# A change to a kernel

A Trainium2 kernel in raw Bass. Each change is traced through the code before it is run; then its result is given, and at the end why.

## The inputs

From the reference program:

~~~python
D_MODEL = 1024
BATCH = 1
SEQ = 512
DEPTH = 2
GRID_W = 64
CTX_LEN = 256
N_EVEN = (DEPTH + 1) // 2
N_ODD = DEPTH // 2
EPS = 1e-6
NA_HEADS = 8
NA_DH = 64
NA_W = NA_HEADS * NA_DH
NA_WIN_R = 8
NA_WIN_C = 16
DN_HEADS = 4
DN_DK = 128
DN_DV = 128
DN_QK_W = DN_HEADS * DN_DK
DN_W = DN_HEADS * DN_DV
DN_CONV_W = 2 * DN_QK_W + DN_W
DN_CONV = 5
DN_CHUNK = 64
MIX0_W = NA_W + DN_W
OFF_DN = 3 * NA_W
OFF_AB = OFF_DN + DN_CONV_W
OFF_Z = OFF_AB + 4 * DN_HEADS
IN0_W = OFF_Z + MIX0_W
HY_W = D_MODEL
HY_ORDER = 2
HY_DIRS = 2
HY_CONV = 3
HY_EMB = 33
HY_BANDS = (HY_EMB - 1) // 2
HY_FFN = 64
HY_TARGET = 1e-2
HY_DECAY_MIN = math.log(HY_TARGET) / 1.5
HY_DECAY_MAX = math.log(HY_TARGET) / 0.3
IN1_W = (HY_ORDER + 1) * HY_W + HY_W
N_MIXERS = 2
NORM_EPS = 1e-6
N_HEADS = 16
N_KV_HEADS = 4
HEAD_DIM = D_MODEL // N_HEADS
KV_GROUP = N_HEADS // N_KV_HEADS
Q_BLOCK = 128
ROPE_THETA = 10000.0
ROPE_PAIRS = HEAD_DIM // 4
RWKV_HEAD = 64
RWKV_HEADS = D_MODEL // RWKV_HEAD
def setup_inputs(seed=0):
    out = dict(first_inputs(seed))
    for name, value in second_inputs(seed + 1).items():
        if name != "x":
            out[name + "_2"] = value
    return out
def setup_inputs(seed=0):
    import zlib
    import numpy as np
    out = dict(_drawn_inputs(seed))
    spreads = {}
    factors = {'rwkv_k_k_2': 4.462, 'rwkv_ln_g_2': 4.603, 'rwkv_ln_b_2': 4.345}
    for name, (base, spread) in spreads.items():
        noise = np.random.default_rng([zlib.crc32(name.encode()), seed]).standard_normal(out[name].shape)
        drawn = base * np.exp(spread * noise) if base else spread * noise
        out[name] = jnp.asarray(drawn.astype(out[name].dtype))
    for name, factor in factors.items():
        out[name] = (out[name] * factor).astype(out[name].dtype)
    return out
~~~

## The kernel

This version passes the check below. Parts that the changes do not touch are left out, as marked.

~~~python
import math
from contextlib import ExitStack
import numpy as np
import concourse.bass as bass
from concourse import mybir
F32 = mybir.dt.float32
ALU = mybir.AluOpType
ACT = mybir.ActivationFunctionType
AX = mybir.AxisListType
ADD, SUB, MUL, MAX, MIN = ALU.add, ALU.subtract, ALU.mult, ALU.max, ALU.min
D = 1024
KT = 8
NX = 512
NC = 256
NT = NX + NC
RNG = ((0, NX), (NX, NC))
SLOT = 2048
NSLOT = 3
FF = 2816
FT = FF // 128
MEM = 49100
# ... lines 22 to 24 left out
    def up(self, *key, by=1):
        self.n += by
        self.count[key] = self.n
        if self.owner is not None:
            self.owner.last = (self.sem, self.n)
        return self.sem, by
    def at(self, *key):
        return self.sem, self.count.get(key, 0)
class Quiet:
    def then_inc(self, *_):
        return self
    def wait_ge(self, *_):
        return self
    def matmul(self, *_, **k):
        return self
    def transpose(self, *_, **k):
        return self
    def activation(self, *_, **k):
        return self
    def tensor_tensor(self, *_, **k):
        return self
    def tensor_scalar(self, *_, **k):
        return self
# ... lines 48 to 61 left out
    def dma_start(self, *_, **k):
        return self
# ... lines 64 to 66 left out
    def wait_ge(self, sem, value):
        assert value > 0 or isinstance(self.h, Quiet), (self.name, sem)
        if self.seen.get(id(sem), 0) < value:
            self.h.wait_ge(sem, value)
            self.seen[id(sem)] = value
class Core:
    def __init__(self, nc, es, ins):
        self.nc, self.es, self.ins = nc, es, ins
        self.mem = es.enter_context(nc.sbuf_tensor("mem", [128, MEM], F32))
        ps = es.enter_context(nc.psum_tensor("ps", [128, 8, 512], F32))
        self.ps = [ps[:, i, :] for i in range(8)]
# ... lines 78 to 82 left out
        self.pe, self.dve, self.act, self.pool, self.sp = (Eng(h, n) for h, n in zip(hs, ("pe", "dve", "act", "pool", "sp")))
        self.eng = {e.name: e for e in (self.pe, self.dve, self.act, self.pool, self.sp)}
        self.real, self.top = real, 0
        for s in self.sigs.values():
            s.n = 0
        self.wmem = self.alloc(NSLOT * SLOT)
        self.slots = [self.wmem[:, i * SLOT:(i + 1) * SLOT] for i in range(NSLOT)]
        self.ring = Ring(self, "slab", self.slots)
    def alloc(self, n):
        a = self.mem[:, self.top:self.top + n]
        self.top += n
        assert self.top <= MEM, self.top
        return a
    def a3(self, x, y):
        return self.alloc(x * y).rearrange("p (a b) -> p a b", b=y)
    def sig(self, name, owner=None):
        s = self.sigs.get(name)
        if s is None:
# ... lines 101 to 103 left out
    def fetch(self, view, src):
        self.ring.fetch(view, src)
    def take(self, view):
# ... lines 107 to 116 stand in the diff
                e.wait_ge(*last)
    def tail(self, *sizes):
        at, out = MEM - sum(sizes), []
        for n in sizes:
            out.append(self.mem[:, at:at + n])
            at += n
        return out
class Ring:
    def __init__(self, K, name, slots, tag=0):
        self.tag = tag
        self.K, self.name, self.slots, self.fetched, self.taken, self.spent_at = K, name, slots, 0, 0, {}
# ... lines 128 to 132 left out
    def lend(self, *holds):
        self.shift = -self.fetched % len(self.slots)
        for i, h in enumerate(holds):
            self.spent_at[self.fetched + i - len(self.slots)] = h
    def fetch(self, view, src):
        n, sp, m = self.fetched, self.K.sp, len(self.slots)
# ... lines 139 to 156 left out
        ins = e.h.matmul(out, l, r, start=(i == 0), stop=(i == n - 1))
# ... lines 158 to 167 left out
def run(*streams):
    for _ in weave(*streams):
        pass
# ... lines 171 to 214 left out
    P = np.zeros((128, 128))
# ... lines 216 to 229 left out
def C(K, n, j=None, w=128):
    o, n_ = CN[n]
    return K.cn[:, o:o + n_] if j is None else K.cn[:, o + j * w:o + (j + 1) * w]
def PVC(K, n, j=0, w=1):
    o, _ = PV[n]
    return K.pvt[:, o + j:o + j + w]
EPS6, EPS128, EPS64, EPSGN, ONE = range(5)
def E_(K, i):
    o, _ = CN["eps"]
    return K.cn[:, o + i:o + i + 1]
def vacant(K, b):
    for sig, key in K.busy.get(b, ()):
        K.pe.wait_ge(*sig.at(*key))
def slabs(cols, mslab=2):
    nm = cols[1] // 128
    return [(cols[0] + m * 128, m, min(mslab, nm - m)) for m in range(0, nm, mslab)]
def linear_pe(K, tag, cols, act, ranges, banks, ev, beside=None, across=0):
    pe, lin, i = K.pe, K.sig("lin", "pe"), 0
    if across:
        (r0, rn), = ranges
# ... lines 250 to 274 left out
def linear_sp(K, w, cols, beside=None, tiles=2, skip=0):
    for c, m, n in slabs(cols)[skip:]:
        K.fetch(kn(n * 128), wsrc(w, c, n * 128))
        for _ in range(tiles if beside else 0):
# ... lines 279 to 282 left out
        for ri, (r0, rn) in enumerate(ranges):
# ... lines 284 to 287 left out
def setup(K):
    K.busy = {}
    K.cn = K.alloc(_cnn)
    K.pvt = K.alloc(_pvn)
    K.xall = K.alloc(KT * NT)
    K.xt = K.xall[:, 0:KT * NX].rearrange("p (k n) -> p k n", n=NX)
    K.xc = K.xall[:, KT * NX:KT * NT].rearrange("p (k n) -> p k n", n=NC)
    rows = K.alloc(1024)
    K.rows, K.rowmem = [rows[:, 0:512], rows[:, 512:1024]], rows[:, 0:512]
    K.csmem, K.spare = K.alloc(512), K.alloc(1)
    K.cs = {n: K.csmem[:, j * 256:j * 256 + 256].rearrange("p (a b) -> p a b", b=32) for j, n in enumerate(("c", "c2"))}
    K.mv = {n: K.a3(nt, 2) for n, (_, nt, _) in MODS.items()}
    ld, gate, zero = K.sig("ld_const"), K.sig("gate", "act"), K.sig("cs_zero", "dve")
# ... lines 301 to 319 left out
def mod_stream(K, banks, bq, jobs, ring=None):
    ring = ring or K.ring
# ... lines 322 to 325 left out
    mm, turn = K.sig("mod_mm", "pe"), K.sig("mod_turn", "pe")
# ... lines 327 to 367 left out
        for i, _ in plan:
# ... lines 369 to 380 left out
def scales(K, name, i_sh, i_sc, g, o=None):
    mv, sc = K.mv[name], K.sig("scales", "dve")
    o = K.a3(8, 2) if o is None else o
    for i in (i_sh, i_sc):
        K.dve.wait_ge(*modulated(K, name, i))
    K.dve.h.tensor_scalar(o, mv[:, i_sc * 8:i_sc * 8 + 8, :], 1.0, None, ADD).then_inc(*sc.up(g, 0))
    K.dve.wait_ge(*sc.at(g, 0))
    K.dve.h.tensor_tensor(o, o, PVC(K, g, 0, 8).unsqueeze(2).broadcast_to([128, 8, 2]), MUL).then_inc(*sc.up(g, 1))
    return *scaled(K, name, i_sh, o), (sc, (g, 1))
class Norm:
    def __init__(self, K, tag, src, ranges, ready, sq, acc, rs, banks, gain=None):
        self.K, self.tag, self.src, self.ready, self.sq, self.acc, self.rsb, self.banks = K, tag, src, ready, sq, acc, rs, banks
# ... lines 393 to 407 left out
    def part(k, sq, acc, r0, rn):
        return (sq[k % 2] if k else acc)[:, r0:r0 + rn]
    def squares(self):
        K, tag, sqs, pl, part = self.K, self.tag, self.sqs, self.pl, self.part
# ... lines 412 to 423 left out
    def sums(self):
        K, tag, sqs, sm, pl, part = self.K, self.tag, self.sqs, self.sm, self.pl, self.part
# ... lines 426 to 436 left out
        R = self.sets()[:len(self.R)]
# ... lines 438 to 443 left out
        K, tag = self.K, self.tag
        K.act.h.activation(q, ss, ACT.Ln, bias=E_(K, EPS6), scale=1.0 / D).then_inc(*self.rs.up(tag, *name, 0))
        K.act.wait_ge(*self.rs.at(tag, *name, 0))
        K.act.h.activation(q, q, ACT.Exp, scale=-0.5).then_inc(*self.rs.up(tag, *name, 1))
    def chain(self):
        K, tag, V, ml, q, r = self.K, self.tag, self.K.dve, self.ml, self.gain[3], self.rsb
# ... lines 450 to 460 left out
        r0, rn = self.R[ri][1]
        return self.rsb[:, r0:r0 + rn]
    def apply(self, dst, post, late=()):
        return apply_norm(self.K, self.tag, self.src, dst, [x for _, x in self.R], self.factors, post, late)
def apply_norm(K, tag, src, dst, ranges, factors, post, late, first=0):
# ... lines 466 to 468 left out
    for ri, (r0, rn) in sorted(enumerate(ranges), key=lambda x: x[0] != first):
# ... lines 470 to 484 left out
def residual(K, tag, name, gi, cols, ranges, banks, beside=None, ready=None):
    lin, ev = K.sig("lin", "pe"), K.sig("res", "dve")
    K.dve.wait_ge(*modulated(K, name, gi))
    for i, m, ri, r0, rn, p in linear_tiles(K, cols, ranges, banks):
# ... lines 489 to 493 left out
        K.dve.h.scalar_tensor_tensor(out=x, in0=p, scalar=K.mv[name][:, gi * 8 + m, ri:ri + 1], in1=x, op0=MUL, op1=ADD).then_inc(*ev.up(tag, i))
# ... lines 495 to 498 left out
    def __init__(self, nt, nqt, q, keys, v, out, bias=None):
        self.nt, self.nqt, self.q, self.keys, self.v, self.out, self.bias = nt, nqt, q, keys, v, out, bias
def attention_memory(K):
    m = K.alloc(6144)
    S = [m[:, i * 768:i * 768 + 768] for i in range(4)]
    return {"all": m, "S": [S[0:2], S[2:4]], "pt": [m[:, 3072:4608], m[:, 4608:6144]],
            "st": [[K.alloc(2) for _ in range(2)] for _ in range(4)]}
def attend(K, tag, pairs, R, ready, bias_in=None):
    jobs = [(p, t) for p in range(len(pairs)) for t in range(pairs[p].nqt)]
    n = len(jobs)
    sc, tr, vl = K.sig("at_scores", "pe"), K.sig("at_turn", "pe"), K.sig("at_values", "pe")
# ... lines 510 to 512 left out
    of = lambda i: pairs[jobs[i][0]]
    groups = lambda i: (2 * of(i).nt + 3) // 4
    copier = lambda i, g: pd if g == groups(i) - 1 else pa
    before = [sum(groups(j) for j in range(i)) for i in range(n)]
    turned = lambda i, g: 4 + (before[i] + g) % 2
    def banks(i, o):
        return (2 * o, 2 * o + 1) if of(i).nt == 6 else (2 * (i % 2) + o,)
# ... lines 520 to 588 left out
        V = K.dve
# ... lines 590 to 615 left out
        A = K.act
# ... lines 617 to 644 left out
    first = [next(j for j in range(n) if jobs[j][0] == p) for p in range(len(pairs))]
# ... lines 646 to 648 left out
    I = K.ins
    mark0 = K.top
    K.id64 = K.alloc(64)
# ... lines 652 to 656 left out
    A, B = scaled(K, "e_mod_b", 0, o)
    loaded = lambda ri, k: (K.sig("ld_ctx" if ri else "ld_x"), (0,))
    mem = ot.rearrange("p k n -> p (k n)")
    n = Norm(K, "e", xt_ap(K), RNG, loaded, [mem[:, 0:768], mem[:, 768:1536]], mem[:, 1536:2304], mem[:, 2304:3072], (2, 4))
    m_pe, m_dve, m_sp = mod_stream(K, (0, 1), 3, mod_jobs(("e_mod_b", 0, 16)))
    steps = m_pe()
    n.squares()
    for _ in range(3):
# ... lines 665 to 671 left out
    mark1 = K.top
    neighbourhood(K, ht, hap, ot)
    K.fence()
    K.top = mark1
    deltanet(K, ht, hap, ot)
    K.fence()
    K.top = mark1
    n = even_out(K, hap, ot)
    K.fence()
    K.top = mark0
    return n
def neighbourhood(K, ht, hap, ot):
    I, W = K.ins, K.ins["e_w_in"]
    qT, kT, vt = K.a3(4, NX), K.a3(4, NT), K.a3(6, 512)
    R = attention_memory(K)
    bias = [[K.alloc(1024).rearrange("p (a b) -> p a b", b=512) for _ in range(2)] for _ in range(2)]
# ... lines 688 to 710 left out
        for i, m, ri, r0, rn, p in linear_tiles(K, (0, 512), RNG[:1], ALL):
# ... lines 712 to 714 left out
        for i, m, ri, r0, rn, p in linear_tiles(K, (512, 512), RNG, ALL):
# ... lines 716 to 745 left out
    at_pe, at_dve, at_act, at_pool, first = attend(K, "na", pairs, R, [(ea, ("nk", 7)), (ev, ("nv", 11))], lambda p, o: (bad, (p, o)))
# ... lines 747 to 787 left out
    I, W = K.ins, K.ins["e_w_in"]
# ... lines 789 to 797 left out
    K.top = mark2
    delta_scan(K, ot, hap, qT, kT, kt, vt, G, BE, GC, EGC, E2, EGL)
def delta_inputs(K, ht, hap, qT, kT, kt, vt):
    W = K.ins["e_w_in"]
# ... lines 802 to 812 left out
    banks = (0, 1, 2, 3)
# ... lines 814 to 822 left out
    def turn(j):
        for g, (g0, w) in enumerate(((0, 4), (4, 2))):
            b = 6 + g
            vacant(K, b)
            sig, key = ready(j)
            K.pe.wait_ge(*sig.at(*key))
            for i in range(w):
                ins = K.pe.h.transpose(K.ps[b][:, i * 128:(i + 1) * 128], src(j)[:, (g0 + i) * 128:(g0 + i + 1) * 128], C(K, "ident"))
            ins.then_inc(*tr.up(j, g))
            K.busy[b] = [(tok, (j, g))]
    def sums(j):
        for ri, (r0, rn) in enumerate(ranges(j)):
# ... lines 835 to 919 left out
    W = K.ins["e_w_in"]
# ... lines 921 to 928 left out
        K.busy[4] = [(dv, ("ab",))]
# ... lines 930 to 941 left out
        K.act.h.activation(T2, T2, ACT.Exp, scale=-1.0).then_inc(*va.up("exp"))
        K.act.wait_ge(*va.at("exp"))
        K.act.h.activation(T2, T2, ACT.Ln, bias=E_(K, ONE)).then_inc(*va.up("ln"))
# ... lines 945 to 951 left out
        V = K.dve
# ... lines 953 to 961 left out
        V.h.tensor_tensor(T1, T1, T2, ADD).then_inc(*dv.up("sp"))
# ... lines 963 to 977 left out
def delta_scan(K, ot, hap, qT, kT, kt, vt, G, BE, GC, EGC, E2, EGL):
    first = K.ring.fetched
    held = K.ring.slots[K.ring.slot(first + 2)]
    own = [[m[:, i * 256:(i + 1) * 256] for i in range(7)] for m in (held, K.alloc(1792))]
    RI = [{"U": w[0], "T": w[1], "P": w[2], "Lm": w[3:5]} for w in own]
# ... lines 983 to 987 left out
    S = K.rows
# ... lines 989 to 995 left out
    on = lambda e: slice(64 * e, 64 * e + 64)
    part = lambda ap, r, c: h3(ap)[on(r), :, on(c)]
# ... lines 998 to 1010 left out
        K.busy[a] = [(ux, (d, i, "x"))] + ([(ex, (d, i, "qs"))] if x else [])
# ... lines 1012 to 1015 left out
        K.busy[b] = [(ux, (d, i, "L"))]
# ... lines 1017 to 1027 left out
        s, q, U, T, P = 1 - d, d, RI[d]["U"], RI[d]["T"], RI[d]["P"]
# ... lines 1029 to 1031 left out
        K.busy[c] = [(inv.cp, (inv.key, "T", 6))]
# ... lines 1033 to 1039 left out
        K.busy[a] = [(inv.cp, (inv.key, "P", 6))]
# ... lines 1041 to 1067 left out
        kk = p[3 * d + 1]
        for e in range(2):
            K.dve.h.tensor_tensor(m3(Lc[d])[on(e)], part(kk, e, e), part(em[d], e, e), MUL).then_inc(*ux.up(d, i, "L", e))
        K.dve.h.tensor_tensor(m3(Lo[d])[on(s)], part(kk, s, q), part(em[d], s, q), MUL).then_inc(*ux.up(d, i, "L"))
# ... lines 1072 to 1467 left out
def long_convolutions(K, ht, yo, F, Fi, Fh, h2, xs, sq, hap, lf):
    I, wi = K.ins, K.ins["o_w_in"]
    G, Y = K.a3(8, 512), K.a3(8, 512)
# ... lines 1471 to 1800 left out
def seven_banks(order, n):
    bank = [{} for _ in range(n)]
    for q, (i, p) in enumerate(order):
        bank[i][p] = q % 8
    return bank
# ... lines 1806 to 1849 left out
def ffn(K, l, ranges, norm):
# ... lines 1851 to 1863 left out
    A, B, tsc = scales(K, name, 3, 4, f"n2g{l}")
# ... lines 1865 to 1880 left out
    def hidden_operand(c):
        def operand(n, j):
            if n in (1, 2, 3):
                K.pe.wait_ge(*hid.at(tag, c, j, {1: "11", 2: "21", 3: "22"}[n]))
            else:
                K.pe.wait_ge(*tp.at(tag, c, j, n))
            return hd[n][:, j, :]
# ... lines 1888 to 1893 left out
    order = seven_order(len(plan))
    bank = seven_banks(order, len(plan))
    units = []
    for i, (kind, c, j, m) in enumerate(plan):
        kt, operand = (j, hidden_operand(c)) if kind == "d" else (4, up_operand)
# ... lines 1899 to 1967 left out
    def sp():
        rows = lambda c, n: wd[c * 1024:c * 1024 + n * 256, :]
# ... lines 1970 to 1987 left out
def attention(K, nx, nc):
    I = K.ins
    mark1 = K.top
# ... lines 1991 to 1994 left out
    lr = [K.sig("ld_cos"), K.sig("ld_sin")]
    for s, dst, src in zip(lr, (cos, sin), ("cosT", "sinT")):
        K.act.h.dma_start(dst, I[src]).then_inc(*s.up(by=16))
    ax = K.a3(8, 2)
    A, B, tsc = scales(K, "mod_b0", 0, 1, "n1g0", ax)
    sc, g = tsc[0], PVC(K, "fin_g", 0, 8).unsqueeze(2)
# ... lines 2001 to 2013 left out
    R = attention_memory(K)
# ... lines 2015 to 2033 left out
    mem = {"S": [K.alloc(2048) for _ in range(2)], "p1": [four[0][3], four[1][3]], "u2": four[2][3], "u3": four[3][3]}
# ... lines 2035 to 2063 left out
def attention_inputs(K, ht, qT, kT, vt, cos, sin, lr, hap):
    I = K.ins
    sq, rs, bb, cc = ([K.alloc(512) for _ in range(2)] for _ in range(4))
    lin, sm, rp = K.sig("lin", "pe"), K.sig("qk_sum", "pe"), K.sig("qk_rope", "pe")
    va, vc, rt, rc, ra = K.sig("qk_sq", "act"), K.sig("qk_nrm", "dve"), K.sig("qk_rot", "dve"), K.sig("qk_cos", "pool"), K.sig("qk_add", "pool")
# ... lines 2069 to 2145 left out
    def pool():
        K.pool.wait_ge(*lr[0].at())
        for i in range(1, n, 2):
            K.pool.wait_ge(*vc.at(i))
            if i >= 4:
                K.pool.wait_ge(*ra.at(i - 4))
# ... lines 2152 to 2154 left out
            K.pool.h.tensor_tensor(dst(i), dst(i), cc[i // 2 % 2], ADD).then_inc(*ra.up(i))
# ... lines 2156 to 2159 left out
    linear_sp(K, I["wq"], (0, 1024))
    linear_sp(K, I["wk"], (0, 256))
    K.fetch(kn(256), wsrc(I["wv"], 0, 256))
# ... lines 2163 to 2165 left out
BUF = 2432
def rwkv(K, norm):
    mark0 = K.top
    hw, ha, hg = K.alloc(NT), K.alloc(NT), K.alloc(NX)
    id64 = K.alloc(64)
# ... lines 2171 to 2184 stand in the diff
    linear_pe(K, "ro", (0, 1024), ready, RNG[:1], ALL, res)
    wo = slabs((0, 1024))
    K.fetch(kn(256), wsrc(K.ins["rwkv_wo"], wo[0][0], 256))
    K.sp.wait_ge(*yo_done.at(7))
    K.sp.h.dma_start(K.xt, K.spill).then_inc(*lx.up(2, by=16))
    linear_sp(K, K.ins["rwkv_wo"], (0, 1024), skip=1)
    K.dve.wait_ge(*lx.at(2))
    done = residual(K, "ro", "mod_b1", 2, (0, 1024), RNG[:1], ALL)
    *sq, acc, rs = K.tail(512, 512, 512, 512)
    n = Norm(K, "ff1", xt_ap(K), RNG[:1], done, sq, acc, rs, (0,))
    n.stats()
    K.fence()
    K.top = mark0
    n = ffn(K, 1, RNG[:1], n)
    ot = K.a3(KT, NX)
    n.apply(lambda k, r0, rn: ot[:, k, :], lambda k, ri, d: K.act.h.activation(d, d, ACT.Copy, scale=PVC(K, "final_g", k)))
    st = K.sig("st_out")
    for k in range(KT):
# ... lines 2203 to 2225 stand in the diff
    def operand(n, p, j):
        _, mix, *_ = jobs[n]
        if p <= 3:
            K.pe.wait_ge(*lp.at(mix, 2 * j + (p > 1)))
# ... lines 2230 to 2236 stand in the diff
    def neighbours(e, sig, k):
        for ri, (r0, rn) in enumerate(RNG):
            a, z = r0, r0 + rn
# ... lines 2240 to 2243 left out
    def lerp(n, k):
        _, j, _, _, rngs, _ = jobs[n]
        w = rngs[-1][0] + rngs[-1][1]
        K.dve.h.scalar_tensor_tensor(out=mixes[n % 2][:, k, 0:w], in0=xx[:, k, 0:w], scalar=PVC(K, "mix", j * 8 + k), in1=u[:, k, 0:w], op0=MUL, op1=ADD).then_inc(*lp.up(j, k))
    def normed(k, q):
        for ri, (r0, rn) in enumerate(RNG):
            K.dve.h.tensor_tensor(u[:, k, r0:r0 + rn], norm.src(k, r0, rn), q[ri], MUL).then_inc(*nml.up("m0", ri, k))
    def dve():
        q = [norm.factors(K.dve, ri) for ri in range(2)]
        normed(0, q)
        for k in range(KT):
# ... lines 2255 to 2258 left out
            K.dve.wait_ge(*(shp if k % 2 else shd).at(k, NX, 2))
# ... lines 2260 to 2263 left out
        for n in range(1, 6):
            if n >= 2:
                sig, key = over(n - 2)
# ... lines 2267 to 2293 stand in the diff
                    P.wait_ge(*lp.at(jobs[n][1], 2 * j))
                    P.h.tensor_tensor(t1[:, j, :], half(n, 2 * j, 1), half(n, 2 * j, 0), SUB).then_inc(*tp.up(n, j, 5))
                    P.wait_ge(*tp.at(n, j, 5))
                    P.wait_ge(*lp.at(jobs[n][1], 2 * j + 1))
                    P.h.tensor_tensor(t2[:, j, :], half(n, 2 * j + 1, 1), t1[:, j, :], SUB).then_inc(*tp.up(n, j, 6))
                    P.h.tensor_tensor(half(n, 2 * j, 1), half(n, 2 * j + 1, 1), half(n, 2 * j, 1), SUB).then_inc(*tp.up(n, j, 7))
                    P.wait_ge(*tp.at(n, j, 6))
                    P.h.tensor_tensor(t4[:, j, :], half(n, 2 * j + 1, 0), t2[:, j, :], SUB).then_inc(*tp.up(n, j, 4))
# ... lines 2302 to 2311 stand in the diff
                return mixes[n % 2][:, k, r0:r0 + rn]
            linear_pe(K, tag, (0, cols), mixed, rngs, ALL, out, across=0 if n else 3)
    def act():
        t = 0
        K.act.wait_ge(*tsc[0].at(*tsc[1]))
        for k in range(KT):
            for ri, (r0, rn) in enumerate(RNG):
                K.act.wait_ge(*nml.at("m0", ri, k))
                post(k, ri, u[:, k, r0:r0 + rn]).then_inc(*nrm.up("m0", ri, k))
        K.act.h.dma_start(K.spill, K.xt).then_inc(*sp_.up(by=16))
        for n, (tag, j, _, cols, rngs, to) in enumerate(jobs):
            if n in units:
                for i, unit in enumerate(units[n]):
                    unit.first()
                    for x in RESULTS:
                        K.act.wait_ge(*sv.at(unit.key, x))
# ... lines 2328 to 2333 stand in the diff
                if cols == 128:
                    K.act.h.activation(to[0][:, r0:r0 + rn], p, to[1]).then_inc(*out.up(tag, i))
                    continue
                if t >= 4:
                    K.act.wait_ge(*st[t % 4].at(t - 4))
                buf = stage[:, t % 4 * 512:t % 4 * 512 + rn]
                K.act.h.activation(buf, p, ACT.Copy).then_inc(*out.up(tag, i))
                K.act.wait_ge(*out.at(tag, i))
                K.act.h.dma_start(K.rkv[m][:, to + r0:to + r0 + rn], buf).then_inc(*st[t % 4].up(t, by=16))
# ... lines 2343 to 2350 stand in the diff
    dve()
    pool()
    sp(act())
class Inverse64:
    def __init__(self, K, key, before, R, lane, d, lraw, np_, id64):
        self.K, self.key, self.before, self.R, self.lane, self.d = K, key, before, R, lane, d
        self.lraw, self.np, self.n, self.id64 = lraw, np_, np_ * 128, id64
        self.mk, self.pr = K.sig(f"inv_mask{lane}", "pool"), K.sig(f"inv_prod{lane}", "pe")
        self.cp, self.u = K.sig(f"inv_copy{lane}", "act"), K.sig(f"inv_u{lane}", "dve")
    def slot(self, l):
        return self.R["Lm"][l % 2][:, 0:self.n]
    def pe(self, b):
# ... lines 2363 to 2365 left out
        many(K, self.np, BY_E, chunky(K.ps[b + 1]), (chunky(self.slot(0)), lambda i, e, h: self.id64[64 * e:64 * e + 64, :])).then_inc(*self.pr.up(key, "t"))
        K.busy[b + 1] = [(self.u, (key, 0))]
        yield
        for l in range(1, 6):
            vacant(K, b + 2)
            K.pe.wait_ge(*self.u.at(key, l - 1))
            turn(K, K.ps[b + 2], R["U"], 0, self.np).then_inc(*self.pr.up(key, "v", l))
# ... lines 2373 to 2401 left out
    def dve(self, b):
        K, key, n = self.K, self.key, self.np
        U = self.R["U"]
# ... lines 2405 to 2446 left out
def many(K, np_, order, out, *terms):
    for i in range(np_):
        for e, h in order:
            ins = group(K.pe, out(i, e, h), [(l(i, e, h), r(i, e, h)) for l, r in terms])
    return ins
def turn(K, bank, src, p0, np_):
# ... lines 2453 to 2500 stand in the diff
        self.loads()
    def later(self, front):
        for _ in range(16):
            yield
        yield from front
# ... lines 2506 to 2512 stand in the diff
            K.sp.h.dma_start(b[:, 0:384], K.ins["hpw"][hp]).then_inc(*s.up(hp, 0, by=16))
            K.sp.h.dma_start(b[:, 384:2432], K.rkv[hp]).then_inc(*s.up(hp, by=16))
    def loaded(self, hp):
        return self.ld[hp % 2].at(hp)
    def part(self, hp):
        b = self.bufs[hp % 2]
        return b[:, 0:128], b[:, 128:256], b[:, 256:384], b[:, 384:896], b[:, 896:1664], b[:, 1664:2432]
    def keys_read(self, e, hp, d):
        if hp:
            e.wait_ge(*self.wp.at(hp - 1, d, 1, "bt"))
    def front_pe(self, hp):
        K, fp, fa, fd = self.K, self.fp, self.fa, self.fd
        w2, a2, g2, r, k, v = self.part(hp)
        P = K.pe
# ... lines 2527 to 2562 stand in the diff
        yield
        A.wait_ge(*fd.at(hp, "kk0"))
        if hp:
            A.wait_ge(*fg.at(hp - 1, 1, "b"))
            A.wait_ge(*fd.at(hp - 1, 1, "kd"))
# ... lines 2568 to 2579 stand in the diff
        A.h.activation(en, en, ACT.Exp, scale=-0.5).then_inc(*fa.up(hp, "rs"))
        for _ in range(4):
            yield
        for ri, (r0, rn) in enumerate(RNG):
# ... lines 2584 to 2590 stand in the diff
        for d in range(2):
            e3, c = m3(ep), 63 * (1 - d)
            for ri, (r0, rn) in enumerate(RNG):
                A.wait_ge(*fp.at(hp, d, "w", ri))
# ... lines 2595 to 2601 stand in the diff
            A.h.activation(ep, en, ACT.Exp, scale=-EXPH).then_inc(*fa.up(hp, d, "ep"))
            A.h.activation(en, en, ACT.Exp, scale=EXPH).then_inc(*fa.up(hp, d, "en"))
            yield
            A.wait_ge(*fd.at(hp, "kk"))
            A.h.activation(m3(self.lane[d]["kkt"])[:, :, 63 - c:64 - c], m3(self.kk)[:, :, 63 - c:64 - c], ACT.Copy).then_inc(*fa.up(hp, d, "kkt"))
            A.wait_ge(*fa.at(hp, d, "ep"))
            if hp >= 2:
                A.wait_ge(*self.out.at(hp - 2))
            A.h.activation(self.WC[hp % 2][d], e3[:, :, c], ACT.Copy).then_inc(*fa.up(hp, d, "wc"))
            yield
            yield
            yield
    def front_dve(self, hp):
# ... lines 2615 to 2621 stand in the diff
        for _ in range(4):
# ... lines 2623 to 2629 stand in the diff
        V.h.tensor_tensor(self.kk, self.kk, en, MUL).then_inc(*fd.up(hp, "kk"))
        for _ in range(5):
            yield
        for d in range(2):
            L = self.lane[d]
            yield
            V.wait_ge(*K.sig("pool_own", "pool").at("rst"))
            if d:
                V.wait_ge(*fg.at(hp, 0, "b"))
            V.wait_ge(*(fd.at(hp, 0, "kd") if d else fd.at(hp, "kk")))
            for ri, (r0, rn) in enumerate(RNG):
                o = slice(r0, r0 + rn) if d == 0 else slice(r0 + rn - 1, r0 - 1 if r0 else None, -1)
                V.wait_ge(*fa.at(hp, d, "w", ri))
                V.h.tensor_tensor_scan(en[:, o], self.rst[:, 0:rn], ep[:, o], 0.0, MUL, ADD).then_inc(*fd.up(hp, d, "sum", ri))
            yield
            self.keys_read(V, hp, d)
            V.wait_ge(*fa.at(hp, d, "a", 1))
            V.h.tensor_scalar(L["kd"], L["b"], -1.0, PVC(K, "k_a", hp), ADD, MUL).then_inc(*fd.up(hp, d, "kd0"))
            V.wait_ge(*fd.at(hp, d, "kd0"))
            V.h.scalar_tensor_tensor(out=L["kd"], in0=L["kd"], scalar=1.0, in1=k, op0=ADD, op1=MUL).then_inc(*fd.up(hp, d, "kd1"))
# ... lines 2650 to 2667 left out
    def front_pool(self, hp):
        K, fa, fd, fg = self.K, self.fa, self.fd, self.fg
        G, bon = K.pool, self.bon[hp % 2]
        for _ in range(13):
            yield
        for d in range(2):
            L = self.lane[d]
            yield
            yield
            G.wait_ge(*fd.at(hp, d, "kd0"))
            G.h.tensor_tensor(L["b"], L["b"], self.kk, MUL).then_inc(*fg.up(hp, d, "b0"))
            yield
            G.wait_ge(*fd.at(hp, d, "kd1"))
            if d == 0:
                if hp >= 2:
                    G.wait_ge(*self.np.at(hp - 2, "bon"))
                G.h.tensor_copy(bon, L["kd"][:, 0:512]).then_inc(*fg.up(hp, d, "bon"))
            else:
                G.wait_ge(*fg.at(hp, 0, "bon"))
                G.h.tensor_tensor(bon, bon, L["kd"][:, 0:512], ADD).then_inc(*fg.up(hp, d, "bon"))
            yield
            G.wait_ge(*fa.at(hp, d, "en"))
            G.wait_ge(*fg.at(hp, d, "b0"))
            G.h.tensor_tensor(L["b"], L["b"], self.en, MUL).then_inc(*fg.up(hp, d, "b"))
            yield
            yield
    def inverse(self, hp, d, x):
        K, L = self.K, self.lane[d]
# ... lines 2696 to 2698 left out
    def work_pe(self, hp, d):
        K, fd, fg, fa, wp, wa, wd = self.K, self.fd, self.fg, self.fa, self.wp, self.wa, self.wd
        L, P, b = self.lane[d], K.pe, 3 * d
        for x in range(2):
            p0, n = PAIRS[1 - x]
            key = (hp, d, x)
            v = chunky(self.vtok[hp % 2], p0)
            nb, rk = chunky(L["lr"], 0, 128), chunky(L["lr"], 0, 128, 64)
# ... lines 2707 to 2720 left out
            if x:
                keys = L["kr"].rearrange("p (a n) -> p a n", n=NT)
                P.wait_ge(*fd.at(hp, d, "rt"))
                wide = by_rows(K, b, "chunks", 128, 0, 128)
# ... lines 2725 to 2765 left out
    def work_act(self, hp, d):
        K, wp, wa = self.K, self.wp, self.wa
        L, A, b = self.lane[d], K.act, 3 * d
        for x in range(2):
            p0, n = PAIRS[1 - x]
# ... lines 2771 to 2800 left out
    def work_dve(self, hp, d):
        K, wp, wa, wd, fd = self.K, self.wp, self.wa, self.wd, self.fd
# ... lines 2803 to 2805 left out
        for x in range(2):
            p0, n = PAIRS[1 - x]
# ... lines 2808 to 2830 left out
            cols = slice(p0 * 128, p0 * 128 + w)
# ... lines 2832 to 2836 left out
            wide = wc[:, 2 * p0:2 * (p0 + n)].rearrange("p (i e) -> p e i", e=2).unsqueeze(3).broadcast_to([128, 2, n, 64])
# ... lines 2838 to 2865 left out
    def finish_pe(self, hp):
        K, wd, sd, sg, sp, np_, na, nd, out = self.K, self.wd, self.sd, self.sg, self.sp, self.np, self.na, self.nd, self.out
        P = K.pe
        w2, a2, g2, r, k, v = self.part(hp)
# ... lines 2870 to 2924 left out
    def finish_dve(self, hp):
        K, wd, sd, sp, np_, na, nd, out = self.K, self.wd, self.sd, self.sp, self.np, self.na, self.nd, self.out
        V = K.dve
        w2, a2, g2, r, k, v = self.part(hp)
        wkv, bon, ga, gb = self.wkv, self.bon[hp % 2], self.ga, self.gb
# ... lines 2930 to 2964 left out
    def finish_pool(self, hp):
        K, wd, sg = self.K, self.wd, self.sg
        G = K.pool
# ... lines 2968 to 3094 left out
~~~

## The check

Each version is built for the chip and then run in the instruction-level simulator with its race detector on. The run must end, and the outputs must be finite and agree with the reference within bounds. A version can fail by a data race, a semaphore race, a deadlock, NaN or inf, wrong values, a read of memory that it has not written, or a refusal by the build. The simulator fills memory that was never written with NaN and refuses most reads of bytes that still belong to an earlier tile.

## Change 1, to the kernel above

~~~diff
--- before.py
+++ after.py
@@ -107,10 +107,11 @@
         return self.ring.take(view)
     def spent(self, n, sig, *key):
         self.ring.spent(n, sig, *key)
-    def fence(self):
+    def fence(self, but=None):
         self.ends = [(e, e.last) for e in (self.pe, self.dve, self.act, self.pool) if e.last]
         for e in (self.pe, self.dve, self.act, self.pool):
-            self.settle(e)
+            if e is not but:
+                self.settle(e)
     def settle(self, e):
         for o, last in self.ends:
             if o is not e:
@@ -2171,14 +2172,16 @@
     own = K.sig("dve_own", "dve")
     K.dve.h.tensor_tensor(id64, C(K, "ident")[:, 0:64], C(K, "ident")[:, 64:128], ADD).then_inc(*own.up("id64r"))
     mark1 = K.top
-    rwkv_inputs(K, hw, ha, hg, norm)
-    K.fence()
-    K.top = mark1
-    Scan(K, hw, ha, hg, id64).run()
+    scan = Scan(K, hw, ha, hg, id64)
+    top, K.top = K.top, mark1
+    rwkv_inputs(K, hw, ha, hg, norm, scan)
+    K.fence(but=K.pe)
+    K.top = top
+    scan.run()
     yo_done = K.sig("fi_out", "dve")
     lx, res = K.sig("ld_x"), K.sig("res", "dve")
     yo = K.yo
-    K.ring.lend([(yo_done, (6,))], [(yo_done, (7,))], [(yo_done, (7,))])
+    K.ring.lend([(scan.wp, (7, d, 1, "wkv")) for d in range(2)], [(yo_done, (7,))], [(yo_done, (7,))])
     def ready(k, r0, rn):
         K.pe.wait_ge(*yo_done.at(k))
         return yo[:, k, :]
@@ -2203,23 +2206,23 @@
         K.sp.wait_ge(*K.sig("nrm_out", "act").at("m1", 0, k))
         K.sp.h.dma_start(K.ins["out"][:, k, :], ot[:, k, :]).then_inc(*st.up(k, by=16))
     K.sp.wait_ge(*st.at(KT - 1))
-def rwkv_inputs(K, hw, ha, hg, norm):
+def rwkv_inputs(K, hw, ha, hg, norm, scan):
     I = K.ins
     u, xx, mix1 = K.a3(KT, NT), K.a3(KT, NT), K.a3(KT, NT)
-    stage = K.alloc(3072)
+    stage, ax = K.alloc(3072), K.a3(8, 2)
     t1, t2, t4 = K.a3(4, 384), K.a3(4, 384), K.a3(4, 384)
-    mem = {"S": [K.alloc(2048)], "p1": [r[:, 0:384] for r in K.rows], "u2": K.alloc(384), "u3": K.alloc(384)}
-    A, B, tsc = scales(K, "mod_b1", 0, 1, "n1g1")
+    mem = {"S": [K.alloc(2048)], "p1": [K.alloc(384) for _ in range(2)], "u2": K.alloc(384), "u3": K.alloc(384)}
+    A, B, tsc = scales(K, "mod_b1", 0, 1, "n1g1", ax)
     nml, nrm, post = K.sig("nrm_mul", "dve"), K.sig("nrm_out", "act"), modulate(K, A, B)
     shd, shp, lp = K.sig("sh_dve", "dve"), K.sig("sh_pool", "pool"), K.sig("lerp", "dve")
     lin, out, sp_ = K.sig("lin", "pe"), K.sig("pj_out", "act"), K.sig("spill")
     st = [K.sig(f"st_rkv{i}") for i in range(4)]
     mixes = [mix1, K.xall.rearrange("p (k n) -> p k n", n=NT)]
     W = I["rwkv_wrkv_2"]
-    jobs = [("rr", 0, W[0], 1024, RNG[:1], 0), ("rk", 2, W[1], 1024, RNG, 512), ("rv", 3, W[2], 1024, RNG, 1280),
-            ("rw", 1, I["w1"], 128, RNG, (hw, ACT.Tanh)), ("ra", 4, I["a1"], 128, RNG, (ha, ACT.Copy)), ("rg", 5, I["g1"], 128, RNG[:1], (hg, ACT.Sigmoid))]
-    sevens = ("rk", "rv")
+    jobs = [("rr", 0, W[0], 1024, RNG[:1], 0), ("rw", 1, I["w1"], 128, RNG, (hw, ACT.Tanh)), ("ra", 4, I["a1"], 128, RNG, (ha, ACT.Copy)),
+            ("rg", 5, I["g1"], 128, RNG[:1], (hg, ACT.Sigmoid)), ("rk", 2, W[1], 1024, RNG, 512), ("rv", 3, W[2], 1024, RNG, 1280)]
     order = seven_order(4)
+    banks = seven_banks(order, 4)
     half = lambda n, k, h: mixes[n % 2][:, k, 384 * h:384 * h + 384]
     tp, pr, sv = K.sig("pj_turn", "pool"), K.sig("sv_prod", "pe"), K.sig("sv_out", "dve")
     wide = [{n: stage[:, 1536 * p + 384 * i:1536 * p + 384 * i + 384] for i, n in enumerate(RESULTS)} for p in range(2)]
@@ -2230,7 +2233,7 @@
             return half(n, 2 * j + (p > 1), p == 3)
         K.pe.wait_ge(*tp.at(n, j, p))
         return half(n, 2 * j, 1) if p == 7 else {5: t1, 6: t2, 4: t4}[p][:, j, :]
-    units = {n: [Seven(K, jobs[n][0], i, 4, 384, mem, lambda p, j, n=n: operand(n, p, j), wide[i % 2], b) for i, b in enumerate(seven_banks(order, 4))] for n in (1, 2)}
+    units = {n: [Seven(K, jobs[n][0], i, 4, 384, mem, lambda p, j, n=n: operand(n, p, j), wide[i % 2], b) for i, b in enumerate(banks)] for n in (4, 5)}
     def over(n):
         tag, _, _, cols, rngs, _ = jobs[n]
         return (pr, (units[n][3].key, 4)) if n in units else (lin, (tag, cols // 128 * len(rngs) - 1))
@@ -2267,27 +2270,32 @@
                 K.dve.wait_ge(*sig.at(*key))
             for k in range(KT):
                 lerp(n, k)
-            if n - 1 in units:
-                results(n - 1)
+        for n in units:
+            results(n)
     def results(n):
         for i, unit in enumerate(units[n]):
             for x, name in enumerate(RESULTS):
-                t = 8 + 16 * (n - 1) + 4 * i + x
+                t = 8 + 16 * (n - 4) + 4 * i + x
                 for b in (4, 5, 6, 7) if t == 8 else (t - 4,) if t >= 12 else ():
                     K.dve.wait_ge(*st[b % 4].at(b))
                 unit.result(name)
+                if x == 0:
+                    scan.ahead("dve", 4 * (n - 4) + i, "mid")
+            scan.ahead("dve", 4 * (n - 4) + i, "end")
     def pool():
         for k in range(1, KT, 2):
             neighbours(K.pool, shp, k)
         P = K.pool
         for n in units:
-            if n > 1:
+            if n > 4:
                 P.wait_ge(*pr.at(units[n - 1][3].key, 7))
             for i, unit in enumerate(units[n]):
                 unit.sums()
+                scan.ahead("pool", 4 * (n - 4) + i - 1, "end")
+                scan.ahead("pool", 4 * (n - 4) + i, "mid")
                 if i:
                     continue
-                if n > 1:
+                if n > 4:
                     sig, key = over(n - 1)
                     P.wait_ge(*sig.at(*key))
                 for j in range(4):
@@ -2302,10 +2310,12 @@
     def pe():
         for n, (tag, j, _, cols, rngs, _) in enumerate(jobs):
             if n in units:
-                for i, p in order:
+                for q, (i, p) in enumerate(order):
                     if p == 1:
                         units[n][i].take()
                     units[n][i].product(p)
+                    if i and p == (3 if i == 1 else 2):
+                        scan.ahead("pe", 4 * (n - 4) + i, "mid", [(q - j) % 8 for j in range(1, 5)])
                 continue
             def mixed(k, r0, rn):
                 K.pe.wait_ge(*lp.at(j, k))
@@ -2328,6 +2338,9 @@
                         at = to + 384 * (int(x[1]) - 1)
                         K.act.h.dma_start(K.rkv[2 * i + int(x[0]) - 1][:, at:at + 384], unit.out[x]).then_inc(*st[t % 4].up(t, by=16))
                         t += 1
+                        if x == RESULTS[0]:
+                            scan.ahead("act", 4 * (n - 4) + i, "mid")
+                    scan.ahead("act", 4 * (n - 4) + i, "end")
                 continue
             for i, m, ri, r0, rn, p in linear_tiles(K, (0, cols), rngs, ALL):
                 K.act.wait_ge(*lin.at(tag, i))
@@ -2343,8 +2356,14 @@
                 t += 1
         return t
     def sp(t):
-        for tag, j, w, cols, rngs, _ in jobs:
+        for n, (tag, j, w, cols, rngs, _) in enumerate(jobs):
             linear_sp(K, w, (0, cols))
+            if n in units:
+                for x in range(2):
+                    K.sp.wait_ge(*st[x].at(8 + 16 * (n - 4) + x))
+                if n == 4:
+                    K.sp.wait_ge(*lp.at(3, KT - 1))
+                scan.load_first(n == 5)
         for i in range(t - 4, t):
             K.sp.wait_ge(*st[i % 4].at(i))
     pe()
@@ -2453,48 +2472,75 @@
     for i in range(np_):
         ins = K.pe.h.transpose(bank[:, i * 128:(i + 1) * 128], src[:, (p0 + i) * 128:(p0 + i + 1) * 128], C(K, "ident"))
     return ins
+AHEAD = {(1, "mid"): 3, (2, "mid"): 8, (3, "mid"): 13, (5, "mid"): 16, (5, "end"): 19, (6, "mid"): 22, (6, "end"): 25}
+FIRST = {2: "ss", 3: "a", 5: "w0", 6: "w1", 7: "v"}
 class Scan:
     def __init__(self, K, hw, ha, hg, id64):
         self.K, self.hw, self.ha, self.hg, self.id64 = K, hw, ha, hg, id64
-        pools = [[K.xall, KT * NT, 0], [K.wmem[:, 2 * BUF:], NSLOT * SLOT - 2 * BUF, 0], [K.rows[1], 512, 0], [K.csmem, 512, 0]]
+        early = [K.alloc(2 * KT * NT), 2 * KT * NT, 0]
+        w = K.wmem
+        pools = [[K.xall, KT * NT, 0], [w[:, SLOT:NSLOT * SLOT - BUF], (NSLOT - 1) * SLOT - BUF, 0], [K.rows[1], 512, 0], [K.csmem, 512, 0]]
+        def taken(q, n):
+            q[2] += n
+            return q[0][:, q[2] - n:q[2]]
         def sc(n):
             for q in pools:
                 if q[2] + n <= q[1]:
-                    q[2] += n
-                    return q[0][:, q[2] - n:q[2]]
+                    return taken(q, n)
             return K.alloc(n)
-        self.bufs = [K.wmem[:, i * BUF:(i + 1) * BUF] for i in range(2)]
+        ec = lambda n: taken(early, n)
+        self.bufs = [ec(BUF), w[:, NSLOT * SLOT - BUF:]]
+        self.rst = K.rowmem
+        self.kk, self.en, self.ep = ec(NT), ec(NT), ec(NT)
+        self.vtok = [ec(NT), sc(NT)]
+        self.lane = [{"kr": ec(2 * NT), "kd": ec(NT), "b": ec(NT)} for _ in range(2)]
+        self.bon = [ec(512), sc(512)]
+        self.WC = [[ec(12), ec(12)], [sc(12), sc(12)]]
         self.yo = K.yo = K.a3(KT, NX)
-        self.rst = K.rowmem
-        self.kk, self.en, self.ep = sc(NT), sc(NT), sc(NT)
-        self.vtok = [sc(NT) for _ in range(2)]
         self.PH, self.PS = ([sc(NT) for _ in range(2)] for _ in range(2))
-        self.lane = []
         for d in range(2):
-            L = {"kr": sc(2 * NT), "kd": sc(NT), "b": sc(NT), "kk": sc(1024), "lr": sc(1024)}
-            L.update({n: sc(512) for n in ("k", "bt", "L", "rb", "U", "T", "P")})
+            L = self.lane[d]
+            L.update({"kk": sc(1024), "lr": sc(1024), "L": w[:, 1024 * d:1024 * d + 512], "rb": w[:, 1024 * d + 512:1024 * d + 1024]})
+            L.update({n: sc(512) for n in ("k", "bt", "U", "T", "P")})
             L.update(Lm=[sc(512), sc(512)], kkt=L["kr"][:, 0:NT], rt=L["kr"][:, NT:NT + NX], tk=L["P"])
-            self.lane.append(L)
         self.YC = [sc(NX) for _ in range(2)]
         self.M = [sc(11 * 64) for _ in range(2)]
-        self.wkv, self.bon = sc(512), [sc(512) for _ in range(2)]
+        self.wkv = sc(512)
         self.ga, self.gb = sc(512), sc(512)
-        self.WC = [[sc(12), sc(12)], [sc(12), sc(12)]]
         self.ld = [K.sig("ld_pair0"), K.sig("ld_pair1")]
         self.fp, self.fa, self.fd, self.fg = K.sig("fr_prod", "pe"), K.sig("fr_act", "act"), K.sig("fr_dve", "dve"), K.sig("fr_pool", "pool")
         self.wp, self.wa, self.wd, self.wg = K.sig("wk_prod", "pe"), K.sig("wk_copy", "act"), K.sig("wk_mask", "dve"), K.sig("wk_rt", "pool")
         self.sp, self.sd, self.sg = K.sig("st_prod", "pe"), K.sig("st_new", "dve"), K.sig("st_first", "pool")
         self.np, self.na, self.nd = K.sig("fi_prod", "pe"), K.sig("fi_act", "act"), K.sig("fi_dve", "dve")
         self.out = K.sig("fi_out", "dve")
-    def run(self):
-        K = self.K
         own = K.sig("pool_own", "pool")
         K.pool.h.memset(self.rst, 1.0).then_inc(*own.up("rst", 0))
         K.pool.wait_ge(*own.at("rst", 0))
         K.pool.h.memset(m3(self.rst)[:, :, 0:1], 0.0).then_inc(*own.up("rst"))
+        self.early = {"pe": self.front_pe(0), "dve": self.front_dve(0), "act": self.front_act(0), "pool": self.front_pool(0)}
+        self.steps, self.first = dict.fromkeys(self.early, 0), {}
+    def ahead(self, e, unit, part, banks=None):
+        if banks and unit in FIRST:
+            self.first[FIRST[unit]] = banks
+        while self.steps[e] < AHEAD.get((unit, part), 0):
+            next(self.early[e], None)
+            self.steps[e] += 1
+        if (unit, part) == (7, "mid") and e in ("pe", "act"):
+            (self.values_pe if e == "pe" else self.values_act)(0)
+    def banks(self, hp, what):
+        return (6, 7, 6, 7) if hp else self.first[what]
+    def load_first(self, v):
+        K, b, s = self.K, self.bufs[0], self.ld[0]
+        if v:
+            K.sp.wait_ge(*s.at(0, "k"))
+            K.sp.h.dma_start(b[:, 1664:2432], K.rkv[0][:, 1280:2048]).then_inc(*s.up(0, by=16))
+            return
+        K.sp.h.dma_start(b[:, 0:384], K.ins["hpw"][0]).then_inc(*s.up(0, 0, by=16))
+        K.sp.h.dma_start(b[:, 384:1664], K.rkv[0][:, 0:1280]).then_inc(*s.up(0, "k", by=16))
+    def run(self):
+        K = self.K
         for f, w, z in ((self.front_pe, self.work_pe, self.finish_pe), (self.front_act, self.work_act, self.finish_act),
                         (self.front_dve, self.work_dve, self.finish_dve), (self.front_pool, self.work_pool, self.finish_pool)):
-            run(f(0))
             for hp in range(9):
                 streams = ([z(hp - 1)] if hp else []) + ([weave(w(hp, 0), w(hp, 1))] if hp < 8 else []) + ([self.later(f(hp + 1))] if hp < 7 else [])
                 run(*streams)
@@ -2506,7 +2552,7 @@
     def loads(self):
         K = self.K
         K.settle(K.sp)
-        for hp in range(8):
+        for hp in range(1, 8):
             if hp >= 2:
                 K.sp.wait_ge(*self.out.at(hp - 2))
             b, s = self.bufs[hp % 2], self.ld[hp % 2]
@@ -2527,36 +2573,52 @@
         for _ in range(3):
             yield
         for ri, (r0, rn) in enumerate(RNG):
-            vacant(K, 6 + ri)
+            bk = self.banks(hp, "ss")[ri]
+            vacant(K, bk)
             P.wait_ge(*fa.at(hp, "sq"))
-            P.h.matmul(K.ps[6 + ri][:, 0:rn], C(K, "bones"), self.en[:, r0:r0 + rn], start=True, stop=True).then_inc(*fp.up(hp, "ss", ri))
-            K.busy[6 + ri] = [(fd, (hp, "max", ri))]
-        yield
-        yield
-        P.wait_ge(*self.loaded(hp))
-        for g, (p0, n) in enumerate(PAIRS):
-            vacant(K, 6 + g)
-            turn(K, K.ps[6 + g], v, p0, n).then_inc(*fp.up(hp, "v", g))
-            K.busy[6 + g] = [(fa, (hp, "v", g))]
+            P.h.matmul(K.ps[bk][:, 0:rn], C(K, "bones"), self.en[:, r0:r0 + rn], start=True, stop=True).then_inc(*fp.up(hp, "ss", ri))
+            K.busy[bk] = [(fd, (hp, "max", ri))]
+        yield
+        yield
+        if hp:
+            self.values_pe(hp)
         for _ in range(5):
             yield
         for ri, (r0, rn) in enumerate(RNG):
             for d in range(2):
                 ds = slice(64 * d, 64 * d + 64)
-                vacant(K, 6 + d)
-                P.h.matmul(K.ps[6 + d][:, 0:rn], a2[ds, :], self.ha[ds, r0:r0 + rn], start=True, stop=True).then_inc(*fp.up(hp, d, "a", ri))
-                K.busy[6 + d] = [(fa, (hp, d, "a", ri))]
+                bk = self.banks(hp, "a")[2 * ri + d]
+                vacant(K, bk)
+                P.h.matmul(K.ps[bk][:, 0:rn], a2[ds, :], self.ha[ds, r0:r0 + rn], start=True, stop=True).then_inc(*fp.up(hp, d, "a", ri))
+                K.busy[bk] = [(fa, (hp, d, "a", ri))]
             yield
             if ri == 0:
                 yield
         for d in range(2):
             ds = slice(64 * d, 64 * d + 64)
             for ri, (r0, rn) in enumerate(RNG):
-                vacant(K, 6 + ri)
-                P.h.matmul(K.ps[6 + ri][:, 0:rn], w2[ds, :], self.hw[ds, r0:r0 + rn], start=True, stop=True).then_inc(*fp.up(hp, d, "w", ri))
-                K.busy[6 + ri] = [(fa, (hp, d, "w", ri))]
+                bk = self.banks(hp, f"w{d}")[ri]
+                vacant(K, bk)
+                P.h.matmul(K.ps[bk][:, 0:rn], w2[ds, :], self.hw[ds, r0:r0 + rn], start=True, stop=True).then_inc(*fp.up(hp, d, "w", ri))
+                K.busy[bk] = [(fa, (hp, d, "w", ri))]
             for _ in range(6):
                 yield
+    def values_pe(self, hp):
+        K = self.K
+        K.pe.wait_ge(*self.loaded(hp))
+        for g, (p0, n) in enumerate(PAIRS):
+            bk = self.banks(hp, "v")[g]
+            vacant(K, bk)
+            turn(K, K.ps[bk], self.part(hp)[5], p0, n).then_inc(*self.fp.up(hp, "v", g))
+            K.busy[bk] = [(self.fa, (hp, "v", g))]
+    def values_act(self, hp):
+        K, A = self.K, self.K.act
+        if hp >= 2:
+            for d in range(2):
+                A.wait_ge(*self.wp.at(hp - 2, d, 1, "wkv"))
+        for g, (p0, n) in enumerate(PAIRS):
+            A.wait_ge(*self.fp.at(hp, "v", g))
+            A.h.activation(self.vtok[hp % 2][:, p0 * 128:(p0 + n) * 128], K.ps[self.banks(hp, "v")[g]][:, 0:n * 128], ACT.Copy).then_inc(*self.fa.up(hp, "v", g))
     def front_act(self, hp):
         K, fp, fa, fd, fg = self.K, self.fp, self.fa, self.fd, self.fg
         A, en, ep = K.act, self.en, self.ep
@@ -2568,12 +2630,8 @@
         A.h.activation(en, self.kk, ACT.Square).then_inc(*fa.up(hp, "sq"))
         for _ in range(5):
             yield
-        if hp >= 2:
-            for d in range(2):
-                A.wait_ge(*self.wp.at(hp - 2, d, 1, "wkv"))
-        for g, (p0, n) in enumerate(PAIRS):
-            A.wait_ge(*fp.at(hp, "v", g))
-            A.h.activation(self.vtok[hp % 2][:, p0 * 128:(p0 + n) * 128], K.ps[6 + g][:, 0:n * 128], ACT.Copy).then_inc(*fa.up(hp, "v", g))
+        if hp:
+            self.values_act(hp)
         A.wait_ge(*fd.at(hp, "max", 1))
         A.h.activation(en, en, ACT.Ln).then_inc(*fa.up(hp, "ln"))
         A.wait_ge(*fa.at(hp, "ln"))
@@ -2584,7 +2642,7 @@
             for d in range(2):
                 self.keys_read(A, hp, d)
                 A.wait_ge(*fp.at(hp, d, "a", ri))
-                A.h.activation(self.lane[d]["b"][:, r0:r0 + rn], K.ps[6 + d][:, 0:rn], ACT.Sigmoid, bias=PVC(K, "a0", d * 8 + hp)).then_inc(*fa.up(hp, d, "a", ri))
+                A.h.activation(self.lane[d]["b"][:, r0:r0 + rn], K.ps[self.banks(hp, "a")[2 * ri + d]][:, 0:rn], ACT.Sigmoid, bias=PVC(K, "a0", d * 8 + hp)).then_inc(*fa.up(hp, d, "a", ri))
             yield
             if ri == 0:
                 yield
@@ -2595,7 +2653,7 @@
                 if d or hp:
                     A.wait_ge(*(fd.at(hp, 0, "q0") if d else fd.at(hp - 1, 1, "q0")))
                     A.wait_ge(*(fa.at(hp, 0, "wc") if d else fa.at(hp - 1, 1, "wc")))
-                A.h.activation(ep[:, r0:r0 + rn], K.ps[6 + ri][:, 0:rn], ACT.Sigmoid, bias=PVC(K, "w0", d * 8 + hp)).then_inc(*fa.up(hp, d, "w", ri))
+                A.h.activation(ep[:, r0:r0 + rn], K.ps[self.banks(hp, f"w{d}")[ri]][:, 0:rn], ACT.Sigmoid, bias=PVC(K, "w0", d * 8 + hp)).then_inc(*fa.up(hp, d, "w", ri))
             yield
             yield
             A.wait_ge(*fd.at(hp, d, "sum", 1))
@@ -2615,7 +2673,7 @@
         K, fp, fa, fd, fg = self.K, self.fp, self.fa, self.fd, self.fg
         V, en, ep = K.dve, self.en, self.ep
         w2, a2, g2, r, k, v = self.part(hp)
-        V.wait_ge(*self.loaded(hp))
+        V.wait_ge(*(self.loaded(hp) if hp else self.ld[0].at(0, "k")))
         if hp:
             V.wait_ge(*fg.at(hp - 1, 1, "b0"))
         V.h.tensor_scalar(self.kk, k, PVC(K, "k_k", hp), None, MUL).then_inc(*fd.up(hp, "kk0"))
@@ -2623,7 +2681,7 @@
             yield
         for ri, (r0, rn) in enumerate(RNG):
             V.wait_ge(*fp.at(hp, "ss", ri))
-            V.h.tensor_scalar(en[:, r0:r0 + rn], K.ps[6 + ri][:, 0:rn], 1e-24, None, MAX).then_inc(*fd.up(hp, "max", ri))
+            V.h.tensor_scalar(en[:, r0:r0 + rn], K.ps[self.banks(hp, "ss")[ri]][:, 0:rn], 1e-24, None, MAX).then_inc(*fd.up(hp, "max", ri))
         for _ in range(4):
             yield
         V.wait_ge(*fa.at(hp, "rs"))
~~~

### Trace

1. Hunks in order.
- `fence(but=None)`: one engine may skip settling.
- `rwkv`: `Scan` is constructed before `rwkv_inputs`; PE skips the fence; the slot 0 lend hold becomes `(scan.wp, (7, d, 1, "wkv"))`.
- `rwkv_inputs`: `ax` and `p1` get their own space; the jobs become rr, rw, ra, rg, rk, rv; units are n = 4, 5.
- `results`, `pool`, `pe`, `act`: `scan.ahead` calls are interleaved.
- `sp`: `load_first` after each seven-product job.
- `Scan`: an `early` region; `L` and `rb` in slot 0; `bufs[1]` at the end of `wmem`; memset of `rst` in the constructor; the pair 0 load is split.
- Fronts: banks come from `self.banks`; value transposes become `values_pe` and `values_act`.

2. Space. `early` holds BUF 2432, three tiles of 768 (2304), vtok 768, lanes 2 × 3072 = 6144, bon 512, WC 24: 12184 of 12288. `w` gives `bufs[1]` 6144 − 2432 = 3712 to 6144, the pool 2048 to 3712 (1664), and `L`/`rb` 0 to 2048. Nothing overlaps. The `sc` requests sum to 19608 against pools of 8832, of which 360 columns stay unfilled, so about 11.1K spills, plus 4096 and 12288: near 27.5K from `mark1`. `rwkv_inputs` takes 18432 + 3088 + 4608 + 2048 + 768 + 768 = 29712, which is 768 above before. The base sizes of `cn` and `pvt` are left out, so the total cannot be formed.

3. Does `early` overwrite live data? It starts at `mark1`, exactly under `u` and `xx` (2 × 6144 = 12288); `mix1` lies beyond. The last reader is `lerp(5, 7)`, key `(3, 7)`, since job 5 has mix 3. SP runs `K.sp.wait_ge(*lp.at(3, KT - 1))` before the first `load_first`. DVE writes `kk` only after `self.ld[0].at(0, "k")`; ACT writes `en` after `kk0`; Pool writes `b` after `kd0`. Every early write is downstream of that wait. `yo` and the `sc` tiles lie over `mix1`, `stage` or `xall`, and the printed early steps do not write them. Others of the `sc` tiles lie in slot 1, `rows[1]` and `csmem` or past `stage`, and the printed early steps do not write those either.

4. Is pair 0 in DRAM before it is read? rr uses t = 0..7; the 128-column jobs use none; rk is 8..23 and rv 24..39, matching `8 + 16 * (n - 4) + 4 * i + x`. SP waits `st[0]` at t = 8 (48, including t = 0, the r row) and `st[1]` at t = 9. This covers k if the first two `RESULTS` names are "11" and "12"; that definition is left out. For v it waits t = 24 and 25 likewise. Destinations are 384 + 1280 = 1664, then 1664 to 2432.

5. Load semaphore: the first two transfers bring `ld[0]` to 16 and 32, in either order. DVE waits 32, the full sum. The Trainium skill's DMA page warns that two transfers sharing a semaphore make an intermediate count meaningless; 32 is not intermediate, because the v transfer waits `s.at(0, "k")` before raising it to 48.

6. PE no longer waits for `loaded(0)` before reading `a2` and `w2`. Is that read unordered? `ss` first waits `fa.at(0, "sq")`; ACT's square waited `kk0`; DVE's `kk0` waited 32. The chain covers the 384 weight columns. `ha` and `hw` were written by ACT before the square on the same strict-FIFO queue, and the same wait covers them.

7. Step counts. PE: `ss` runs at next 4, the `a` pair at 11 and 13, `w0` at 14, `w1` at 20. AHEAD gives 3, 8, 13, 16, 22 at units 1, 2, 3, 5, 6, so `FIRST` names ss = 2, a = 3, w0 = 5, w1 = 6, and v = 7. ACT: square 2, Ln 7, a 11 and 13, w0 14, en 16, wc 17, w1 20, en 22, wc 23. DVE: kk0 1, max 5, kk 9, sum 15, kd0 16, then 21 and 22. Pool: b0 16, bon 17, b 18, then 22, 23, 24. All are reached by 25. DVE's tail after kd1 is left out, but six steps per direction fit. PE stops at 22 with nothing but yields remaining.

8. Deadlock, first trips. DVE at unit 1 waits for the k load. SP must first fetch four rk slabs through three slots; the fourth needs unit 0 spent, and DVE has already emitted all of unit 0's results. `lp(3, 7)` precedes `results` on DVE and needs only `over(3)`, rg. ACT stored unit 0 before reaching unit 1. This progresses.

9. Deadlock, middle and last. At unit 2, PE takes banks (q−1)%8 and (q−2)%8 through `vacant`, then waits for the square from unit 1. DVE's max follows result "11" of unit 2, whose product 2 is already issued. At unit 5, ACT's w0 feeds DVE's sum, which feeds ACT's en: steps 14, 15, 16, all at mid. Pool's `b` (end of 5) comes after `sums` of unit 6 and before DVE's second sum at unit 6. ACT's w1 needs `q0`, placed in DVE's end of 5. Unit 7 has the v load, whose SP wait is on unit 4 stores. No printed cycle appears. `seven_order` is left out; a lent bank whose product needs a later one to be consumed would block, and that cannot be tested here.

10. Banks: a product returning to a lent bank has to meet `K.busy[bk]`, set to the front's reader. `Seven.product` is left out. `self.first` is filled in `pe()`, which runs before `dve()`, `pool()` and `act()`, so every reader finds its bank list.

11. PE without the fence. PE writes only PSUM, and the printed claims go through `vacant`. Its SBUF reads in pair 0 need producers. `vtok[0]` is now ACT's last early write, but DVE, ACT and Pool settle against each other before any work; PE's product with v needs operands they make afterwards. SP calls `K.settle(K.sp)` before loading `bufs[1]` over slots 1 and 2, and `ends` still includes PE.

12. `rst` is memset early in `rows[0]`. `p1` has moved out of `K.rows`, so the later products do not clobber it. Does the incoming norm's data lie there? Its buffer is left out; it spans 768 columns, wider than the 512 of `rowmem`. `ax` sits before `t1`, away from a tail buffer.

13. Lent slot 0 holds `L` and `rb`. Its hold is PE's final `wkv` in both directions. Whether either is read after it lies in left-out lines. The same key already guards reuse of `vtok`, so it marks the end of a direction's value products. Slots 1 and 2 wait for `(yo_done, (7,))`.

14. Weighing. No printed line yields a certain fault. The riskiest new access is the early pair 0 writing over `u` and `xx`, closed by `K.sp.wait_ge(*lp.at(3, KT - 1))` and the `ld[0]` chain. The remaining doubts are a deadlock through the product order and a race on slot 0 or `rows`, all behind unseen lines. The forecast is a pass.

Verdict before the run: it passes the check (chance of passing: 71 in 100).

### Result

The version failed with a data race.

~~~text
RaceCondition: Single-core race (core 0)
WRITE(mem) without proper synchronization with prior op READ(mem) that updates st_rkv0 to 160, but this WRITE only waited on st_rkv0 >= 144. The prior op is SDMA packets on HWDGE queue of Activation (qActDynamicHW) engines 0,1,2,3,4,5,6,7,8,9,10,11,12,13,14,15 (#46 on engine 0).
Prior Instruction I-16337 : ACT DMACopy wait:S[sv_out]>=316 out=[dt.float32@rkv_set+1574144:[[2048, 128], [1, 384]]] in=[dt.float32@mem_set+38654:[[49100, 128], [1, 384]]] queue=qActDynamicHW mode=Copy oob_is_err=True cce_op=AluOpType.bypass single_packet=False ant_dge_precooked=True  update:S[st_rkv0]+=16
Current Instruction I-27059 : ACT Activation wait:S[wk_prod]>=8 out=[dt.float32@mem_set+38654:[[49100, 128], [1, 256]]] in=[dt.float32@ps_set+2560:[[4096, 128], [1, 256]], 0, 1, 0] func=ActivationFunctionType.Copy  update:S[wk_copy]++1
~~~

## Trying a fix

Value 160 of `st_rkv0` belongs to store t = 36, the tenth on `st[0]`. It reads `stage` at mem 38654 for `rkv` pair 6. The Activation of `wk_copy`, writing a scan tile there, is ordered only after 144, store t = 32. That count is what DVE waited before result t = 36. `fence` settles compute engines and omits DMAs. Formerly every engine waited for pair 0's load, which SP issued after its closing waits on t = 36 to 39. The early `load_first` and `for hp in range(1, 8):` removed that order. A repair here can order ACT, DVE and Pool after the last four stores before the scan work that writes tiles over `stage`. SP's closing loop has `t` and `st`, and follows all early pair 0 work, so the waits fit there. PE writes no SBUF.

~~~diff
--- before.py
+++ after.py
@@ -2366,5 +2366,6 @@
                 scan.load_first(n == 5)
         for i in range(t - 4, t):
-            K.sp.wait_ge(*st[i % 4].at(i))
+            for e in (K.sp, K.dve, K.act, K.pool):
+                e.wait_ge(*st[i % 4].at(i))
     pe()
     dve()
~~~

Stores t = 36 to 39 all complete before ACT, DVE or Pool starts the remaining scan work, so all four `stage` regions are closed, including those the message does not name. The waits follow the early steps in each engine's stream, and the stores depend on nothing after them, so no cycle arises. No space changes. The remaining risk is a hidden race behind left-out `work_pe` lines, on lent slot 0 or from PE skipping the fence. A pass is likelier. Chance of passing: 84 in 100.

The patched version passed the check.

The message and the run confirm that the order after store t = 36 was missing; they do not show that the other three stores were exposed or that ACT, DVE and Pool each need the waits, and nothing was run on a chip. The patch cures the fault and keeps the early pair 0 work. It gives up overlap between those stores and scan work outside `stage`. Waits just before the first writes over `stage` are another place. The hidden race in the forecast did not show.

## Why change 1 failed

The rule, from the Trainium skill's DMA page: a wait for a transfer's full completion increment shows that it has finished with its bytes; issue order on the ACT queue alone does not. Before the change, DVE's wait on `loaded(0)` carried SP's closing waits to compute. After it, `loaded(1)` is the first load that follows them, and the message shows that the write it names, in pair 0's work, is not ordered behind it. On a chip the store could send overwritten v values.

The trace in hindsight. Step 3 stopped short: "`yo` and the `sc` tiles lie over `mix1`, `stage` or `xall`, and the printed early steps do not write them." It closed the matter for the early steps only and did not ask what orders the later work after the last reader of `stage`, which is a DMA. Step 11 then counted engine settlements, `K.settle(K.sp)` among them, without asking which compute engine inherits `for i in range(t - 4, t)`.

The printed code showed the missing order: `self.ends` holds four compute engines; `loads` now runs `range(1, 8)`; the last `load_first` call follows waits on the unit stores only up to t = 24 and 25. Placing the requests summed in step 2 in order puts 12288 (`early`) + 4096 (`yo`) + 3584 (spilled before it) = 19968 columns ahead of lane 1's `"k"`. `stage` begins at 18432, so that tile starts at `stage` + 1536, where the second `wide` set begins. The lines of `work_act` that write the tile are left out; the message gives that write. The patched version leaves this placement as it is and orders the writers instead.

Step 14 guessed at slot 0 or `rows`; the message names neither. Its "No printed line yields a certain fault" overlooked this missing order, and its forecast of a pass was wrong.

To carry over. When a load is moved ahead of a wait for outstanding stores, list every buffer those stores read and find, for each later compute write there, a wait that still follows the stores' completion; a fence over compute engines' signals does not supply it.
